# Two-stream modulated trunk: HGRN, S5, gMLP and convolution mixers, then MLP

A Trainium2 kernel in Tile, and a series of changes to it. Each change is traced through the code, then its result is given.

The kernel normalises and modulates blocks of context and latent tokens, runs their mixers and then an MLP, keeping most activations with channels on partitions. Weights and activations are split into `hi` and `lo` parts, and TensorE sums three products per tile in PSUM (`gemm_cm`, `gemm_tm`). `hgrn_local` builds each 128-token score matrix `at` level by level, while `s5_lat` runs two scans per group on VectorE between two rotations. Python generators such as `hgrn_local`, `s5_lat` and `ada_late` are stepped in turn so that engines overlap. Tile pools with tags and `bufs` hand out the slots, and Tile derives the waits between conflicting accesses from the reads and writes of each tile.

## The inputs

The reference program's inputs, by name, type and shape:

~~~text
x_prompt: float32 [1, 256, 1024]
x_sample: float32 [1, 2048, 1024]
state_hgrn: float32 [1, 1, 2, 4, 64, 64]
state_s5_re: float32 [1, 1, 2, 16, 64]
state_s5_im: float32 [1, 1, 2, 16, 64]
c: float32 [1, 1024]
c_ctx: float32 [1024]
norm1_g: float32 [1, 1024]
norm2_g: float32 [1, 1024]
ada_w: float32 [1, 1024, 6144]
ada_b: float32 [1, 6144]
w_in: float32 [1, 1024, 2560]
conv_w: float32 [1, 31, 256]
conv_b: float32 [1, 256]
conv_ln_g: float32 [1, 256]
conv_ln_b: float32 [1, 256]
gmlp_norm_g: float32 [1, 256]
gmlp_ws: float32 [1, 4, 128, 128]
gmlp_bs: float32 [1, 4, 128]
hgrn_lb_logits: float32 [2, 1, 256]
hgrn_norm_g: float32 [1, 256]
s5_a_re: float32 [1, 2, 16, 64]
s5_a_im: float32 [1, 2, 16, 64]
s5_log_dt: float32 [1, 2, 16]
s5_b_re: float32 [1, 2, 16, 64, 16]
s5_b_im: float32 [1, 2, 16, 64, 16]
s5_c_re: float32 [1, 2, 16, 16, 64]
s5_c_im: float32 [1, 2, 16, 16, 64]
s5_d: float32 [1, 256]
s5_glu_w: float32 [1, 256, 256]
s5_glu_b: float32 [1, 256]
w_out: float32 [1, 1024, 1024]
mlp_w1: float32 [1, 1024, 4096]
mlp_w2: float32 [1, 4096, 1024]
final_norm_g: float32 [1024]
~~~

## The kernel

This version passes the check below. Parts that the changes do not touch are left out, as marked.

~~~python
import math
from contextlib import ExitStack
import numpy as np
import concourse.bass as bass
import concourse.tile as tile
from concourse import mybir
from concourse._compat import with_exitstack
F32 = mybir.dt.float32
F32R = mybir.dt.float32r
I32 = mybir.dt.int32
AF = mybir.ActivationFunctionType
ALU = mybir.AluOpType
AX = mybir.AxisListType
PSUM = bass.MemoryType.PSUM
DRAM = bass.MemoryType.DRAM
D_MODEL = 1024
GW = 256
GRID_W = 64
EPS = 1e-6
F_MIN = 1e-30
CONV_K = 31
PAD = 15
HEADS = 4
DK = 64
S5G = 16
S5L = 8
CTX = 256
LAT = 2048
TOK = CTX + LAT
JC = CTX // S5L
JL = LAT // S5L
J = JC + JL
CH = 128
NCH = TOK // CH
TWO_PI = 2.0 * math.pi
BLOCKS = [(0, 256, 0)] + [(256 + 512 * i, 512, 1) for i in range(4)]
DEFER = (1, 3)
AHEAD = 2
X0 = 3132
ROT = ((0, 1, 2, 3), (0, 1))
P1_ORDER = [1, 2, 3, 4, 0]
class Carve:
    def __init__(self, tile_):
        self.t, self.end, self.tags, self.n = tile_, 0, {}, {}
    def tile(self, shape, dt, tag, name, bufs=1):
        size = int(np.prod(shape[1:]))
        if tag not in self.tags:
            self.tags[tag] = (self.end, size)
            self.end += size * bufs
        at, most = self.tags[tag]
        i = self.n[tag] = (self.n.get(tag, -1) + 1) % bufs
        assert size <= most and self.end <= self.t.shape[1]
        v = self.t[:, at + i * most:at + i * most + size]
        if len(shape) > 2:
            v = v.rearrange("p (a b) -> p a b", a=shape[1])
        return v
@with_exitstack
def trunk_kernel(ctx, tc, I, O):
    nc = tc.nc
    V, A, G, PE, SP = nc.vector, nc.scalar, nc.gpsimd, nc.tensor, nc.sync
    dram = ctx.enter_context(tc.tile_pool(name="dram", bufs=1, space=DRAM))
    cst = ctx.enter_context(tc.tile_pool(name="cst", bufs=1))
    wts = ctx.enter_context(tc.tile_pool(name="wts", bufs=1))
    act = ctx.enter_context(tc.tile_pool(name="act", bufs=1))
    psums = {}
    uid = [0]
    def nm(s):
        uid[0] += 1
        return f"{s}_{uid[0]}"
    def pg():
        return psums["g"].tile([128, 512], F32, tag="pg", name=nm("pg"))
    def pa():
        return psums["a"].tile([128, 512], F32, tag="pa", name=nm("pa"))
    def pb():
        return psums["b"].tile([128, 512], F32, tag="pb", name=nm("pb"))
    def pdd():
        return psums["d"].tile([128, 512], F32, tag="pd", name=nm("pd"))
    def psc():
        return psums["s"].tile([128, 1024], F32, tag="ps", name=nm("psc"))
    def f32(ap):
        return ap.bitcast(F32)
    def const(name, shape, src, dt=F32, pool=None, q=None):
        t = (pool or cst).tile(shape, dt, tag=name, name=name)
        (q or SP).dma_start(t, src)
        return t
    s5p = cst.tile([128, 3, 16], F32, tag="s5p", name="s5p")
# ... lines 87 to 93 left out
    ones = cst.tile([128, 128], F32, tag="ones", name="ones")
    V.memset(ones, 1.0)
    hones = cst.tile([128, 128], F32, tag="hones", name="hones")
# ... lines 97 to 99 left out
    hind = cst.tile([128, 2], F32, tag="hind", name="hind")
    V.tensor_copy(hind, hones[:, 0:128:64])
    epsb = cst.tile([128, 1], F32, tag="epsb", name="epsb")
    V.memset(epsb, EPS)
    lb = cst.tile([128, 4], F32, tag="lb", name="lb")
    omlb = cst.tile([128, 4], F32, tag="omlb", name="omlb")
    lbt = cst.tile([128, 4], F32, tag="lbt", name="lbt")
# ... lines 107 to 114 left out
    def wtile():
        return wts.tile([128, 2, 1024], F32R, tag="whl", name=nm("whl"), bufs=4)
    def split_unit(raw, pool_only, w=1024, every=3, t=None):
        t = t or wtile()
        hi, lo = t[:, 0, :], t[:, 1, :]
        A.activation(hi[:, :w], raw[:, :w], AF.Copy)
        nlo[0] += 1
        if pool_only or nlo[0] % every == 0:
            for h_ in (slice(0, 512), slice(512, w)):
                G.tensor_tensor(lo[:, h_], raw[:, h_], f32(hi[:, h_]), ALU.subtract)
        else:
            V.tensor_tensor(lo[:, :w], raw[:, :w], f32(hi[:, :w]), ALU.subtract)
        return hi, lo
    def load_unit(src, pool_only=True, every=3):
        raw = wts.tile([128, 1024], F32, tag="wraw", name=nm("wraw"), bufs=3)
        SP.dma_start(raw, src)
        return split_unit(raw, pool_only, every=every)
    kept = {}
    def kept_unit(name, i, pool_only=True, every=3, keep=True):
        t = wtile()
        if (name, i) in kept:
            SP.dma_start(f32(t), f32(kept[name, i]))
            return t[:, 0, :], t[:, 1, :]
        raw = wts.tile([128, 1024], F32, tag="wraw", name=nm("wraw"), bufs=3)
        SP.dma_start(raw, I[name][i])
        split_unit(raw, pool_only, every=every, t=t)
        kept[name, i] = dt_(f"{name}_hl{i}", [128, 2, 1024], F32R)
        SP.dma_start(f32(kept[name, i]), f32(t))
        return t[:, 0, :], t[:, 1, :]
    def gemm_cm(ps, n, unit, hs, ts=None):
        ts = ts or slice(0, n)
        hi, lo = unit
        for k in range(8):
            wh, wl = hi[:, k * 128:(k + 1) * 128], lo[:, k * 128:(k + 1) * 128]
            xh, xl = hs[k]
            PE.matmul(ps[:, :n], wh, xh[:, ts], start=k == 0, stop=False)
            PE.matmul(ps[:, :n], wh, xl[:, ts], start=False, stop=False)
            PE.matmul(ps[:, :n], wl, xh[:, ts], start=False, stop=k == 7)
    csil = cst.tile([128, 8, 2], F32, tag="csil", name="csil")
    A.activation(csil, cond, AF.Sigmoid)
    V.tensor_tensor(csil, csil, cond, ALU.mult)
    adaT = cst.tile([128, 48, 2], F32, tag="adaT", name="adaT")
    gs1 = cst.tile([128, 2, 8], F32, tag="gs1", name="gs1")
    gs2 = cst.tile([128, 2, 8], F32, tag="gs2", name="gs2")
    def dt_(name, shape, dt=F32):
        return dram.tile(shape, dt, tag=name, name=name)
    NB = len(BLOCKS)
# ... lines 162 to 172 left out
    def xblock(pool, b, bufs=1, w=None, halves=1, engs=None, pos=False):
        t0, n, _ = BLOCKS[b]
        x8 = pool.tile([128, 8, w or n], F32, tag="x8", name=nm("x8"), bufs=bufs)
        for h_ in range(halves):
            ks = slice(h_ * 8 // halves, (h_ + 1) * 8 // halves)
            SP.dma_start(x8[:, ks, :n], I["xT"][:, t0:t0 + n].rearrange("(k p) t -> p k t", p=128)[:, ks])
            if pos and h_ == 0:
                SP.dma_start(posr, I["pos_r"])
                SP.dma_start(posc, I["pos_c"])
        if b > 0:
            r0 = (t0 - CTX) // GRID_W
            nr = n // GRID_W
            for k in range(8):
                v = x8[:, k, :n].rearrange("p (r c) -> p r c", c=GRID_W)
                if k < 4:
                    p_ = posr[:, k, r0:r0 + nr].unsqueeze(2).to_broadcast([128, nr, GRID_W])
                else:
                    p_ = posc[:, k - 4, :].unsqueeze(1).to_broadcast([128, nr, GRID_W])
                (engs or (G, V))[k % len(engs or (G, V))].tensor_tensor(v, v, p_, ALU.add)
        return x8
    def rms_rstd(pool, x8, n, eng=None, ps=None, cols=False):
        acc = None
        for k in range(8):
            sq = pool.tile([128, x8.shape[2]], F32, tag="sq", name=nm("sq"), bufs=2)
            A.activation(sq[:, :n], x8[:, k, :n], AF.Square)
            if acc is None:
                acc = sq
            else:
                (eng or G).tensor_tensor(acc[:, :n], acc[:, :n], sq[:, :n], ALU.add)
        ps = ps or pa()
        if cols:
            return rstd_cols(acc, n, 1.0 / D_MODEL, ps)
        PE.matmul(ps[:, :n], ones, acc[:, :n], start=True, stop=True)
        return rstd_of(ps, n, 1.0 / D_MODEL)
    def rstd_sums(sq, n, ps, heads=1):
        ind = hind if heads > 1 else ones[:, 0:1]
        for i in range(n // 128):
            PE.matmul(ps[:, i * heads:(i + 1) * heads], sq[:, i * 128:(i + 1) * 128], ind, start=True, stop=True)
    def rstd_rows(n, scale, ps, heads=1, in_place=False, sums=None):
        m = n // 128
        r = act.tile([128, 8], F32, tag="rcol", name=nm("rcol"), bufs=2)[:, :m * heads]
# ... lines 214 to 222 left out
        rstd = act.tile([128, 512], F32, tag="rstd", name=nm("rstd"), bufs=2)
        A.activation(rstd[:, :n], ps[:, :n], AF.Copy)
        return rstd
    def rstd_cols(sq, n, scale, ps, heads=1, in_place=False):
        rstd_sums(sq, n, ps, heads=heads)
        return rstd_rows(n, scale, ps, heads, in_place)
    def rstd_of(ps, n, scale, in_place=False):
        A.activation(ps[:, :n], ps[:, :n], AF.Sqrt, bias=epsb, scale=scale)
        rstd = ps if in_place else act.tile([128, 512], F32, tag="rstd", name=nm("rstd"), bufs=2)
        V.reciprocal(rstd[:, :n], ps[:, :n])
        return rstd
    def hl(pool, w=512):
        hi = pool.tile([128, w], F32R, tag="hi", name=nm("hi"))
        lo = pool.tile([128, w], F32R, tag="lo", name=nm("lo"))
        return hi, lo
    def modulate1(pool, hpool, x8, n, rstd, gain, shift, k, w=512, t=None):
        if t is None:
            t = pool.tile([128, w], F32, tag="hm", name=nm("hm"), bufs=2)
        V.scalar_tensor_tensor(t[:, :n], x8[:, k, :n], gain[:, k:k + 1], rstd[:, :n], ALU.mult, ALU.mult)
        hi, lo = hl(hpool, w)
        A.activation(hi[:, :n], t[:, :n], AF.Identity, bias=shift[:, k:k + 1])
        V.scalar_tensor_tensor(lo[:, :n], t[:, :n], shift[:, k:k + 1], f32(hi[:, :n]), ALU.add, ALU.subtract)
        return hi, lo
    def modulate(pool, hpool, x8, n, rstd, gain, shift, w=512, hms=None):
        return [modulate1(pool, hpool, x8, n, rstd, gain, shift, k, w, hms and hms[k % 2]) for k in range(8)]
    rt8 = cst.tile([128, 16], F32, tag="rt8", name="rt8")
    def s5_pack(pk):
        cut = lambda o, k: pk[:, 16 * o:16 * o + 16 * k]
        pw = {q: (cut(2 + i, 1), cut(3 + i, 1)) for i, q in ((0, 1), (2, 2), (4, 4))}
        pb = [cut(8 + 16 * i, 16).rearrange("p (g n) -> p g n", g=16) for i in range(2)]
        pc = [cut(40 + 16 * i, 16).rearrange("p (g n) -> p g n", g=16) for i in range(2)]
        return cut(0, 1), cut(1, 1), pw, pb, pc
    def cmul(eng, o, a, b, tmp):
        eng.tensor_tensor(o[0], a[0], b[0], ALU.mult)
        eng.tensor_tensor(tmp, a[1], b[1], ALU.mult)
        eng.tensor_tensor(o[0], o[0], tmp, ALU.subtract)
        eng.tensor_tensor(o[1], a[0], b[1], ALU.mult)
        eng.tensor_tensor(tmp, a[1], b[0], ALU.mult)
        eng.tensor_tensor(o[1], o[1], tmp, ALU.add)
    def s5_small(sp):
        def sm(tag, shape=(128, 16)):
            return sp.tile(list(shape), F32, tag=tag, name=nm(tag))
# ... lines 265 to 267 left out
        def tt(o, a, b, op):
            V.tensor_tensor(o, a, b, op)
# ... lines 270 to 288 left out
        MAGIC = 12582912.0
# ... lines 290 to 299 left out
        def sincos(si, co, cm1, r):
            A.activation(si, r, AF.Sin)
            A.activation(cm1, r, AF.Sin, scale=0.5)
            V.scalar_tensor_tensor(cm1, cm1, -2.0, cm1, ALU.mult, ALU.mult)
            V.tensor_scalar(co, cm1, 1.0, None, ALU.add)
# ... lines 305 to 330 left out
        def csq(o, a):
            tt(o[0], a[0], a[0], ALU.mult)
            tt(t1, a[1], a[1], ALU.mult)
            tt(o[0], o[0], t1, ALU.subtract)
            V.scalar_tensor_tensor(o[1], a[0], 2.0, a[1], ALU.mult, ALU.mult)
# ... lines 336 to 355 left out
    def s5_tables(sp, scr, small):
        def sm(tag, shape=(128, 16)):
            return sp.tile(list(shape), F32, tag=tag, name=nm(tag))
# ... lines 359 to 389 left out
        for q in range(4):
# ... lines 391 to 403 left out
            for ri in range(2):
# ... lines 405 to 407 left out
                ps = psums["t" if q < 2 else "u"].tile([128, 512], F32, tag="pt", name=nm("pt"))
# ... lines 409 to 426 left out
            ps = psums["t" if q < 2 else "u"].tile([128, 512], F32, tag="pt", name=nm("pt"))
# ... lines 428 to 438 left out
    def s5_kernels():
        for s in range(8):
            SP.dma_start(tabD[:, 16 * s:16 * s + 16, 0:128].rearrange("g c f -> c g f"),
                         kdD[:, :, 7 - s:15 - s, :].rearrange("c g d o -> c g (d o)"))
    def ada_late(ap_):
        c32 = cond32(ap_)
        for q in range(16):
            aws = []
            for r in range(2):
                aw = ap_.tile([128, 4, 256], F32, tag="awt", name=nm("awt"), bufs=2)
                SP.dma_start(aw, I["ada_w1"][q, :, 4 * r:4 * r + 4, :])
                aws.append(aw)
            ada_unit(pb(), aws, c32, ap_, slice(16 + 2 * q, 18 + 2 * q))
            if q == 11:
                for c in range(2):
                    V.scalar_tensor_tensor(gs2[:, c, :], adaT[:, 32:40, c], 1.0, n2g, ALU.add, ALU.mult)
            yield
    tot = cst.tile([128, 4, NCH], F32, tag="tot", name="tot")
    def pass1_save(b, hs):
        n = BLOCKS[b][1]
        if b != P1_ORDER[-1]:
            for k in range(8):
                SP.dma_start(f32(hD[b][0, :, k, :]), f32(hs[k][0][:, :n]))
                SP.dma_start(f32(hD[b][1, :, k, :]), f32(hs[k][1][:, :n]))
    def pass1_h(b, xp, hp, pre):
        t0, n, c = BLOCKS[b]
        x8, rstd = pre
        hs = modulate(xp, hp, x8, n, rstd, gs1[:, c, :], adaT[:, 0:8, c])
        pass1_save(b, hs)
        return hs
    def pass1_x(b, xp):
        x8 = xblock(xp, b, w=512, halves=4)
        return x8, rms_rstd(xp, x8, BLOCKS[b][1], V)
    def gemm_tm(ps, w, xs, wh, wl, first, last):
        xh, xl = xs
        PE.matmul(ps[:, :w], xh, wh, start=first, stop=False)
        PE.matmul(ps[:, :w], xl, wh, start=False, stop=False)
        PE.matmul(ps[:, :w], xh, wl, start=False, stop=last)
    def t_out(b, i, ps, vt, p1):
        A.activation(vt[:, i, :], ps[:, 0:256], AF.Copy)
        st = p1.tile([128, 256], F32, tag="st", name=nm("st"), bufs=2)
# ... lines 480 to 483 left out
    def vt_tile(p1):
        return p1.tile([128, 4, 256], F32, tag="vt", name=nm("vt"), bufs=2)
    def q_out(b, ps, p1):
        n = BLOCKS[b][1]
        qn = p1.tile([128, 512], F32, tag="qn", name=nm("qn"))
        A.activation(qn[:, :n], ps[:, :n], AF.Sigmoid)
        V.tensor_tensor(qn[:, :n], ps[:, :n], qn[:, :n], ALU.mult)
        return qn
    def f_tile(p1):
        return p1.tile([128, 1024], F32, tag="f", name=nm("f"), bufs=2)
    def f_out(b, h, ps, f):
        n = BLOCKS[b][1]
        v = f[:, (h % 2) * n:(h % 2 + 1) * n]
        A.activation(v, ps[:, :n], AF.Sigmoid)
        A.activation(v, v, AF.Identity, bias=lb[:, h:h + 1], scale=omlb[:, h:h + 1])
    def pass1_t(b, hs, p1):
        us = [kept_unit("w_p1t", i) for i in range(4)]
        vt = vt_tile(p1)
        for i in range(BLOCKS[b][1] // CH):
            ps = pg()
            for k in range(8):
                wh, wl = (x[:, (k % 2) * 512:(k % 2) * 512 + 512] for x in us[k // 2])
                gemm_tm(ps, 512, [x[:, i * 128:(i + 1) * 128] for x in hs[k]], wh, wl, k == 0, k == 7)
            t_out(b, i, ps, vt, p1)
        return vt
    def pass1_g(b, pair, hs, p1):
        n = BLOCKS[b][1]
        ps = pg()
        gemm_cm(ps, n, kept_unit("w_p1c", 3 * pair), hs)
        qn = q_out(b, ps, p1)
        f = f_tile(p1)
        for hh in range(2):
            ps = pg()
            gemm_cm(ps, n, kept_unit("w_p1c", 3 * pair + 1 + hh), hs)
            f_out(b, 2 * pair + hh, ps, f)
        return qn, f
    def cond32(rpool):
        c32 = rpool.tile([128, 8, 32], F32, tag="c32", name=nm("c32"))
        G.memset(c32, 0.0)
        G.tensor_copy(c32[:, :, 0:2], csil)
        return c32
    def ada_unit(pt, aws, c32, rpool, blocks):
        for r in range(2):
            for j in range(4):
                PE.matmul(pt[32 * j:32 * j + 32, 0:256], c32[:, 4 * r + j, :], aws[r][:, j, :],
                          start=r == 0, stop=r == 1)
        row = rpool.tile([128, 256], F32, tag="row", name=nm("row"))
        A.activation(row, pt[:, 0:256], AF.Copy)
        for j in range(2):
            PE.matmul(pt[:, 256 + 2 * j:258 + 2 * j], row[:, j * 128:(j + 1) * 128], sel, start=True, stop=True)
        V.tensor_tensor(adaT[:, blocks, :], pt[:, 256:260].rearrange("p (j c) -> p j c", j=2),
                        adab[:, blocks].unsqueeze(2).to_broadcast([128, 2, 2]), ALU.add)
    def first_block(b, adap, xp, hp, p1):
        t0, n, c = BLOCKS[b]
        m = n // CH
        w = 512 + 2 * 128
        def load(k):
            aw = adap.tile([128, 8, 256], F32, tag="aw", name=nm("aw"), bufs=2)
            SP.dma_start(aw, I["ada_w0"][k])
            raw = wts.tile([128, 1024], F32, tag="wraw", name=nm("wraw"), bufs=3)
            SP.dma_start(raw[:, 0:512], I["w_p1t"][k // 2][:, (k % 2) * 512:(k % 2) * 512 + 512])
            SP.dma_start(raw[:, 512:w].rearrange("p (u f) -> p u f", u=2),
                         I["w_p1c"][0:2, :, k * 128:(k + 1) * 128].rearrange("u p f -> p u f"))
            return aw, raw
        c32 = cond32(adap)
        x8 = xblock(xp, b, w=512, halves=4, engs=(V, G, V), pos=True)
        loads = [load(k) for k in range(4)]
        yield
        ps = pg()
        for k in range(0, 8, 2):
            sq = [xp.tile([128, 512], F32, tag=tag, name=nm("sq"), bufs=2) for tag in ("sq", "hm")]
            for i in range(2):
                A.activation(sq[i][:, :n], x8[:, k + i, :n], AF.Square)
            V.tensor_tensor(sq[0][:, :n], sq[0][:, :n], sq[1][:, :n], ALU.add)
            PE.matmul(ps[:, :n], ones, sq[0][:, :n], start=k == 0, stop=k == 6)
        rstd = rstd_of(ps, n, 1.0 / D_MODEL)
        yield
        pts, pcs = None, None
        hs, ws_ = [], []
        def ready(k):
            aw, raw = loads[k]
            ada_unit(pa(), (aw[:, 0:4], aw[:, 4:8]), c32, adap, slice(k, k + 9, 8))
            V.scalar_tensor_tensor(gs1[:, :, k], adaT[:, 8 + k, :], 1.0, n1g[:, k:k + 1].to_broadcast([128, 2]),
                                   ALU.add, ALU.mult)
            hs.append(modulate1(xp, hp, x8, n, rstd, gs1[:, c, :], adaT[:, 0:8, c], k))
            ws_.append(split_unit(raw, True, w))
        ready(0)
        for k in range(8):
            if k < 7:
                ready(k + 1)
            hi, lo = ws_[k]
            if k == 0:
                pts = [psums["w"].tile([128, 512], F32, tag="pw", name=nm("pw")) for _ in range(m - 1)] + [pg()]
                pcs = [pg(), pg()]
            for i in range(m):
                gemm_tm(pts[i], 512, [x[:, i * 128:(i + 1) * 128] for x in hs[k]], hi[:, 0:512], lo[:, 0:512],
                        k == 0, k == 7)
            for i in range(2):
                ws = slice(512 + 128 * i, 640 + 128 * i)
                PE.matmul(pcs[i][:, :n], hi[:, ws], hs[k][0][:, :n], start=k == 0, stop=False)
                PE.matmul(pcs[i][:, :n], hi[:, ws], hs[k][1][:, :n], start=False, stop=False)
                PE.matmul(pcs[i][:, :n], lo[:, ws], hs[k][0][:, :n], start=False, stop=k == 7)
            if k + 4 < 8:
                loads.append(load(k + 4))
        state0.append((b, pts, pcs, hs, p1))
    state0 = []
    def first_out():
# ... lines 591 to 599 left out
        ps = pg()
        gemm_cm(ps, n, kept_unit("w_p1c", 2), hs)
        f_out(b, 1, ps, f)
        first.extend((hs, vt, (qn, f)))
    first = []
    def hgrn_local(b, pair, qn, f, vt, p1, qz, Sx, masks_):
        t0, n, c = BLOCKS[b]
        n2 = 2 * n
        m = n // CH
        m2 = 2 * m
        c0 = t0 // CH
        def w(tag):
            return p1.tile([128, 1024], F32, tag=tag, name=nm(tag), bufs=2)
        kt, q, at = w("kt"), w("q"), w("at")
        f = f[:, :n2]
        for hh in range(2):
            for d in range(2):
                SP.dma_start(q[64 * d:64 * d + 64, hh * n:(hh + 1) * n], qn[hh * 64:hh * 64 + 64, :n])
        G.tensor_scalar(kt[:, :n2], f, -1.0, 1.0, ALU.mult, ALU.add)
        V.tensor_scalar(f, f, F_MIN, None, ALU.max)
        sc = psc()
        for i in range(m2):
            s_ = slice(i * 128, i * 128 + 128)
            PE.matmul(sc[:, s_], kt[:, s_], q[:, s_], start=True, stop=True)
        V.tensor_tensor(q[:, :n2], q[:, :n2], f, ALU.mult)
        A.activation(at[:, :n2], sc[:, :n2], AF.Copy)
        yield
        tcur = f
        tnx = p1.tile([128, 768], F32, tag="tnx", name=nm("tnx"), bufs=2)
        a3 = at[:, :n2].rearrange("p (m t) -> p m t", t=128)
        for lv in range(7):
            cs = 1 << lv
            mm = n2 // (2 * cs)
            def v4(t, lo_, hi_, half):
                return t[lo_:hi_, :n2].rearrange("p (m two c) -> p m two c", two=2, c=cs)[:, :, half, :]
            tv = tcur.rearrange("p (m two) -> p m two", two=2)
            def tb(lo_, hi_, half):
                return tv[lo_:hi_, :, half:half + 1].to_broadcast([64, mm, cs])
            if lv < len(qz):
                z = qz[lv]
            else:
                z = p1.tile([128, 1024], F32, tag="qzr", name=nm("qzr"), bufs=2)
# ... lines 642 to 644 left out
            A.activation(v4(z, 64, 128, 0), v4(q, 64, 128, 0), AF.Copy)
            sc = psc()
            hm = mm // 2
            for hh in range(2):
                for i in range(hh * m, hh * m + m):
                    s_ = slice(i * 128, i * 128 + 128)
                    PE.matmul(sc[:, s_], kt[:, s_], z[:, s_], start=True, stop=True)
                hs_ = slice(hh * hm, hh * hm + hm)
                for eng, lo_, hi_, half in ((V, 0, 64, 0), (G, 64, 128, 1)):
                    kv = v4(kt, lo_, hi_, half)[:, hs_, :]
                    eng.tensor_tensor(kv, kv, tb(lo_, hi_, 1 - half)[:, hs_, :], ALU.mult)
            V.tensor_tensor(v4(q, 0, 64, 1), v4(q, 0, 64, 1), tb(0, 64, 0), ALU.mult)
            V.tensor_tensor(v4(q, 64, 128, 0), v4(q, 64, 128, 0), tb(64, 128, 1), ALU.mult)
            if lv == 6:
                V.tensor_tensor(tot[:, 2 * pair:2 * pair + 2, c0:c0 + m],
                                tv[:, :, 0].rearrange("p (h m) -> p h m", h=2),
                                tv[:, :, 1].rearrange("p (h m) -> p h m", h=2), ALU.mult)
            else:
                nxt = tnx[:, 512 * (lv % 2):512 * (lv % 2) + mm]
                V.tensor_tensor(nxt, tv[:, :, 0], tv[:, :, 1], ALU.mult)
                tcur = nxt
            s3 = sc[:, :n2].rearrange("p (m t) -> p m t", t=128)
            if lv >= 5:
                for o_ in range(0, 128, cs):
                    x_ = o_ ^ cs
                    A.activation(a3[o_:o_ + cs, :, x_:x_ + cs], s3[o_:o_ + cs, :, x_:x_ + cs], AF.Copy)
            else:
                V.copy_predicated(a3, masks_[:, lv, :].unsqueeze(1).to_broadcast([128, m2, 128]), s3)
            yield
        SP.dma_start(qD[b][:, 2 * pair:2 * pair + 2, :], q[:, :n2].rearrange("p (h t) -> p h t", h=2))
        pt = psc()
        for i in range(m2):
            PE.transpose(pt[:, i * 128:i * 128 + 128], kt[:, i * 128:i * 128 + 128], ident)
        A.activation(kt[:, :n2], pt[:, :n2], AF.Copy)
        po = psc()
        for i in range(m):
            for hh in range(2):
                h = 2 * pair + hh
                PE.matmul(po[hh * 64:hh * 64 + 64, i * 128:i * 128 + 128], vt[:, i, h * 64:h * 64 + 64],
                          at[:, hh * n + i * 128:hh * n + i * 128 + 128], start=True, stop=True)
        ol = at
        A.activation(ol[:, :n], po[:, :n], AF.Copy)
        SP.dma_start(oD[b][:, pair, :], ol[:, :n])
        for hh in range(2):
            h = 2 * pair + hh
            for i in range(m):
                o_ = 512 + (hh * m + i) * 64
                PE.matmul(po[:, o_:o_ + 64], kt[:, hh * n + i * 128:hh * n + i * 128 + 128],
                          vt[:, i, h * 64:h * 64 + 64], start=True, stop=True)
# ... lines 694 to 719 left out
    def s5_io(sp):
        s0 = sp.tile([128, 2, 16], F32, tag="s0", name="s0")
        SP.dma_start(s0[:, 0, :], I["state_s5_re"])
        SP.dma_start(s0[:, 1, :], I["state_s5_im"])
        return s0
    def s5_ctx(sp, phc, rtc):
        def w(tag):
            return sp.tile([128, 16, JC], F32, tag=tag, name=nm(tag))
        u = w("u")
        pu = pdd()
        for q in range(4):
            zc = sp.tile([JC, 8, 64], F32, tag="zc", name=nm("zc"), bufs=2)
            SP.dma_start(zc, s5uD[0][:, 64 * q:64 * q + 64].rearrange("(j s) c -> j s c", s=8))
            uc = sp.tile([JC, 4, 128], F32, tag="uc", name=nm("uc"))
# ... lines 734 to 740 left out
        for q in range(4):
            ta = sp.tile([128, 4, 256], F32, tag="ta", name=nm("ta"), bufs=2)
# ... lines 743 to 753 left out
        yield
        def rot(eng, a):
            m = [w(f"m{i}") for i in range(4)]
            for o, x, y_ in ((m[0], a[0], phc[0]), (m[1], a[1], phc[1]), (m[2], a[1], phc[0]), (m[3], a[0], phc[1])):
                eng.tensor_tensor(o, x, y_, ALU.mult)
            return m
# ... lines 760 to 769 left out
        so = sp.tile([128, 2, 16], F32, tag="so", name="so")
# ... lines 771 to 782 left out
        for q in range(4):
            tb = sp.tile([128, 4, 384], F32, tag="tb", name=nm("tb"), bufs=2)
# ... lines 785 to 790 left out
        for qh in range(2):
            yc = sp.tile([128, 4, 256], F32, tag="ta", name=nm("yc"), bufs=2)
# ... lines 793 to 800 left out
    def s5_lat(sp, s0):
        pk = sp.tile([128, 72 * 16], F32, tag="pk", name="pk2")
        SP.dma_start(pk, smD)
        _, _, _, pb, pc = s5_pack(pk)
        for q in range(4):
            cs = slice(64 * q, 64 * q + 64)
            zl = sp.tile([128, 2, 8, 64], F32, tag="zl", name=nm("zl"))
            for a in range(2):
                SP.dma_start(zl[:, a], s5uD[1][1024 * a:1024 * a + 1024, cs].rearrange("(j s) c -> j s c", s=8))
            ul = sp.tile([128, 2, 4, 128], F32, tag="ul", name=nm("ul"))
# ... lines 811 to 813 left out
            yl = sp.tile([128, 2, 8, 64], F32, tag="yl", name=nm("yl"))
            for gq in range(4):
                g = 4 * q + gq
                def w(tag, bufs=2):
                    return sp.tile([128, JL], F32, tag=tag, name=nm(tag), bufs=bufs)
                tab = sp.tile([128, 640], F32, tag="tab", name=nm("tab"), bufs=2)
                SP.dma_start(tab, tabD[g])
                ph = sp.tile([128, 2, JL], F32, tag="ph", name=nm("ph"), bufs=2)
                v = [ph[:, ri, :].rearrange("p (a b) -> p a b", a=16) for ri in range(2)]
                cmul(G, v, [x[:, g, :].unsqueeze(1).to_broadcast([128, 16, 16]) for x in pb],
                     [x[:, g, :].unsqueeze(2).to_broadcast([128, 16, 16]) for x in pc],
                     sp.tile([128, 16, 16], F32, tag="tC", name=nm("tC")))
# ... lines 826 to 834 left out
                d2 = sp.tile([128, 2, JL], F32, tag="d", name=nm("d"), bufs=2)
# ... lines 836 to 839 left out
                def rot(a, dve):
                    m = [w(f"m{i}", 1 if i < 3 else 2) for i in range(4)]
                    for i, (x, y_) in enumerate(((0, pr), (1, pi), (1, pr), (0, pi))):
                        (V if i in dve else G).tensor_tensor(m[i], a[:, x, :], y_, ALU.mult)
                    return m
                m = rot(d2, ROT[0])
                V.tensor_tensor(m[0], m[0], m[1], ALU.add)
                V.tensor_tensor(m[2], m[2], m[3], ALU.subtract)
                gg = sp.tile([128, 2, JL], F32, tag="d", name=nm("gg"), bufs=2)
                for ri in range(2):
                    V.tensor_tensor_scan(gg[:, ri, :], rt8[:, g:g + 1].to_broadcast([128, JL]), m[2 * ri],
                                         s0[:, ri, g:g + 1], ALU.mult, ALU.add)
                m = rot(gg, ROT[1])
                hh = sp.tile([128, 2, JL], F32, tag="hh", name=nm("hh"), bufs=2)
                e = JL - 1
                V.tensor_copy(hh[0:64, :, 0], s0[0:64, :, g])
                V.tensor_copy(hh[64:128, :, e], s0[64:128, :, g])
                for ri, (x, y_, op) in enumerate(((m[0], m[1], ALU.subtract), (m[2], m[3], ALU.add))):
                    V.tensor_tensor(hh[0:64, ri, 1:JL], x[0:64, 0:e], y_[0:64, 0:e], op)
                    V.tensor_tensor(hh[64:128, ri, 0:e][:, ::-1], x[64:128, 0:e], y_[64:128, 0:e], op)
                ps = pdd()
                for a in range(2):
                    as_ = slice(128 * a, 128 * a + 128)
                    PE.matmul(ps[:, as_], u[:, as_], tab[:, 0:128], start=True, stop=False)
                    PE.matmul(ps[:, as_], hh[:, 0, as_], tab[:, 384:512], start=False, stop=False)
                    PE.matmul(ps[:, as_], hh[:, 1, as_], tab[:, 512:640], start=False, stop=True)
                A.activation(yl[:, :, :, 16 * gq:16 * gq + 16],
                             ps[:, :JL].rearrange("j (a s c) -> j a s c", a=2, s=8), AF.Copy)
                yield
            for a in range(2):
                SP.dma_start(s5yD[1][1024 * a:1024 * a + 1024, cs].rearrange("(j s) c -> j s c", s=8), yl[:, a])
    def s5_out(b, sp):
        t0, n, _ = BLOCKS[b]
        yt = sp.tile([128, n // 128, 256], F32, tag="ytk", name=nm("ytk"))
        src = s5yD[0] if b == 0 else s5yD[1][t0 - CTX:t0 - CTX + n]
        SP.dma_start(yt[:, :n // 128, :], src.rearrange("(i p) c -> p i c", p=128))
        yc = []
        for hf in range(2):
            ps = pb()
            for i in range(n // 128):
                PE.transpose(ps[:, i * 128:(i + 1) * 128], yt[:, i, hf * 128:(hf + 1) * 128], ident)
            y = sp.tile([128, n], F32, tag=f"yo{hf}", name=nm("yo"))
            A.activation(y[:, :n], ps[:, :n], AF.Copy)
            t = sp.tile([128, n], F32, tag="gt", name=nm("gt"))
            A.activation(t[:, :n], ps[:, :n], AF.Square)
            c_ = 2.0 * math.sqrt(2.0 / math.pi)
            V.tensor_scalar(t[:, :n], t[:, :n], c_ * 0.044715, c_, ALU.mult, ALU.add)
            V.tensor_tensor(t[:, :n], t[:, :n], y[:, :n], ALU.mult)
            A.activation(t[:, :n], t[:, :n], AF.Sigmoid)
            V.tensor_tensor(y[:, :n], y[:, :n], t[:, :n], ALU.mult)
            yc.append(y)
        for hf in range(2):
            ps = pb()
            for k in range(2):
                PE.matmul(ps[:, :n], gluw[:, k, hf * 128:hf * 128 + 128], yc[k][:, :n], start=k == 0, stop=k == 1)
            sg = sp.tile([128, n], F32, tag="gt", name=nm("sgd"))
            A.activation(sg[:, :n], ps[:, :n], AF.Sigmoid, bias=glub[:, hf:hf + 1])
            V.tensor_tensor(sg[:, :n], sg[:, :n], yc[hf][:, :n], ALU.mult)
            SP.dma_start(mixD[b][:, 6 + hf, :], sg[:, :n])
    def pass2(b, p2, hp, hs, Sx, gates, gmg, gmw, gmb):
# ... lines 900 to 902 left out
        if hs is None:
            hs = []
            for k in range(8):
                hi, lo = hl(hp)
                SP.dma_start(f32(hi[:, :n]), f32(hD[b][0, :, k, :]))
                SP.dma_start(f32(lo[:, :n]), f32(hD[b][1, :, k, :]))
                hs.append((hi, lo))
        def w(tag, bufs=1):
            return p2.tile([128, 512], F32, tag=tag, name=nm(tag), bufs=bufs)
# ... lines 912 to 921 left out
            yield
        us = [kept_unit("w_p2t", i, False, 2) for i in range(2)]
        vraw = p2.tile([128, 4, 256], F32, tag="vraw", name=nm("vraw"), bufs=1)
        sr = p2.tile([128, 8], F32, tag="sr", name=nm("sr"))
        ssq, rs = sr[:, 0:4], sr[:, 4:8]
        for i in range(m):
            ps = pg()
# ... lines 929 to 937 left out
        yield
        A.activation(rs[:, :m], ssq[:, :m], AF.Sqrt, bias=epsb, scale=1.0 / GW)
        V.reciprocal(rs[:, :m], rs[:, :m])
        for i in range(m):
# ... lines 942 to 968 left out
    def hgrn_out(b, pair, p2, sg, Sx):
# ... lines 970 to 972 left out
        def w(tag, bufs=1):
            return p2.tile([128, 512], F32, tag=tag, name=nm(tag), bufs=bufs)
# ... lines 975 to 993 left out
    def conv(b, p2):
        t0, n, c = BLOCKS[b]
        u2 = p2.tile([128, 2, n + 2 * PAD], F32, tag="u2", name=nm("u2"), bufs=1)
# ... lines 997 to 1005 left out
        def w(tag, bufs=1):
            return p2.tile([128, n], F32, tag=tag, name=nm(tag), bufs=bufs)
# ... lines 1008 to 1033 left out
    def tmp(p3, n):
        return p3.tile([128, n], F32, tag="t", name=nm("t"), bufs=4)
    def mix_out(b, p3, hp, tick, sqp=None, w=None):
        t0, n, c = BLOCKS[b]
        x8 = xblock(p3, b, p3_bufs[n])
        hs = []
        for k in range(8):
            mx = tmp(p3, n)
            SP.dma_start(mx, mixD[b][:, k, :])
            hi, lo = hl(hp, w or n)
            A.activation(hi[:, :n], mx, AF.Copy)
            V.tensor_tensor(lo[:, :n], mx, f32(hi[:, :n]), ALU.subtract)
            hs.append((hi, lo))
        for o in range(8):
            ps = pg()
            gemm_cm(ps, n, load_unit(I["w_out"][o], False, 3 if b == 0 else 3), hs)
            V.scalar_tensor_tensor(x8[:, o, :n], ps[:, :n], adaT[:, 16 + o, c:c + 1], x8[:, o, :n],
                                   ALU.mult, ALU.add)
            tick()
        return x8, rms_rstd(sqp or p3, x8, n, V if sqp else G, cols=b == 0)
    def mlp_in(b, x8, rstd, p3, hp, hms=None):
        n, c = BLOCKS[b][1:]
        return modulate(p3, hp, x8, n, rstd, gs2[:, c, :], adaT[:, 24:32, c], n, hms)
    def mlp_up(b, quart, h2, p3, hp, tick):
        n = BLOCKS[b][1]
        fs = []
        for f in range(8):
            ps = pg()
            gemm_cm(ps, n, load_unit(I["mlp_w1"][8 * quart + f], False, 3 if b == 0 else 3), h2)
            r = tmp(p3, n)
            A.activation(r, ps[:, :n], AF.Relu)
            V.tensor_tensor(r, r, r, ALU.mult)
            hi, lo = hl(hp, n)
            A.activation(hi, r, AF.Copy)
            V.tensor_tensor(lo, r, f32(hi), ALU.subtract)
            fs.append((hi, lo))
            tick()
        return fs
# ... lines 1072 to 1093 left out
    posr = cst.tile([128, 4, 32], F32, tag="posr", name="posr")
    posc = cst.tile([128, 4, 64], F32, tag="posc", name="posc")
    n2g = cst.tile([128, 8], F32, tag="n2g", name="n2g")
    fng = cst.tile([128, 8], F32, tag="fng", name="fng")
    cvw = cst.tile([128, 2, 31], F32, tag="cvw", name="cvw")
    cvb = cst.tile([128, 2], F32, tag="cvb", name="cvb")
    lng = cst.tile([128, 2], F32, tag="lng", name="lng")
    lnb = cst.tile([128, 2], F32, tag="lnb", name="lnb")
    hgg = cst.tile([128, 2], F32, tag="hgg", name="hgg")
    glub = cst.tile([128, 2], F32, tag="glub", name="glub")
# ... lines 1104 to 1113 left out
    def pool(stack, name, bufs=1, side="left"):
        return stack.enter_context(tc.tile_pool(name=name, bufs=bufs, side=side))
    def psum(stack, **banks):
        for key, n in banks.items():
            psums[key] = stack.enter_context(tc.tile_pool(name=nm("ps" + key), bufs=n, space=PSUM))
    def run(gen):
        for _ in gen:
            pass
    def step(gen, k=1):
        for _ in range(k):
            next(gen, None)
    psum(ctx, g=3, a=1)
    e2 = ExitStack()
    spool = pool(e2, "spool", side="right")
    scr = spool.tile([128, 2, 2304], F32, tag="Sl", name="scr")
    hp = None
    with ExitStack() as e1:
        p1a = pool(e1, "p1a")
        es = ExitStack()
        s5s = pool(es, "s5s")
        s5t = pool(es, "s5t")
        psum(es, t=1)
        with ExitStack() as ea:
            psum(ea, w=3)
            adap = pool(ea, "adap")
            hp = pool(e2, "hp", 8, side="right")
            ex = ExitStack()
            xp = pool(ex, "xp", side="right")
            start = first_block(P1_ORDER[0], adap, xp, hp, p1a)
            step(start, 1)
            small = s5_small(s5s)
# ... lines 1145 to 1153 left out
        psum(e1, s=2)
        Sx = [spool.tile([128, 4, 4, 64], F32, tag="Sc", name="Sc"),
              spool.tile([128, 4, LAT // CH + 2, 64], F32, tag="Sl", name="Sl")]
        pre = pass1_x(P1_ORDER[1], xp)
        state = [hs, vt, pre]
        def prep(i):
            b, pair = P1_ORDER[i // 2], i % 2
            if i == 0:
                g_ = gates
            else:
                if pair == 0:
                    state[1] = pass1_t(b, state[0], p1a)
                g_ = pass1_g(b, pair, state[0], p1a)
            vt = state[1]
            if pair == 1 and i // 2 + 1 < NB:
                state[0] = pass1_h(P1_ORDER[i // 2 + 1], xp, hp, state[2])
                if i // 2 + 2 < NB:
                    state[2] = pass1_x(P1_ORDER[i // 2 + 2], xp)
                else:
                    ex.close()
            return g_ + (vt,)
        ready = [prep(0), prep(1)]
        p1 = pool(e1, "p1")
        masks_ = const("masks", [128, 5, 128], I["masks"], I32, p1, SP)
        qz = [p1.tile([128, 1024], F32, tag=f"qz{lv}", name=f"qz{lv}") for lv in range(3)]
        for z in qz:
            G.memset(z, 0.0)
        prev = None
        for i in range(2 * NB):
            cur = hgrn_local(P1_ORDER[i // 2], i % 2, *ready[i], p1, qz, Sx, masks_)
            for _ in range(5):
                step(cur)
# ... lines 1186 to 1190 left out
            if i + 2 < 2 * NB:
                ready.append(prep(i + 2))
        run(prev)
        hs = state[0]
        p2 = pool(e2, "p2", side="right")
        gm = [const("gmg", [128, 256], I["gmlp_norm_g"], F32, p2, SP),
              const("gmw", [128, 4, 128], I["gmlp_ws"], F32, p2, SP),
              const("gmb", [128, 2, 128], I["gmlp_bs"], F32, p2, SP)]
# ... lines 1199 to 1211 left out
    def x0():
        return Carve(x0p.tile([128, X0], F32, tag="x0", name=nm("x0")))
    gluw = lcst.tile([128, 2, 256], F32, tag="gluw", name="gluw")
# ... lines 1215 to 1218 left out
    phc = sk.tile([128, 2, 16, JC], F32, tag="phc", name="phc")
    SP.dma_start(phc.rearrange("p r g j -> p (r g j)"), phcD)
    phc = [phc[:, 0], phc[:, 1]]
    rtc = sk.tile([128, 16, JC], F32, tag="rtc", name="rtc")
# ... lines 1223 to 1249 left out
    def tick():
        nt[0] += 1
        if nt[0] % 3 == 0:
            step(s5)
            step(late)
    def none():
        pass
    class Sq:
        def tile(self, shape, dt, tag, name, bufs):
            return p2.tile([128, 512], F32, tag="uv", name=name, bufs=2)
    x8, rstd = mix_out(0, x0(), hp, tick, Sq(), 512)
    e2.close()
    e4 = ExitStack()
    h30 = pool(e4, "h30", 19, side="right")
    p30 = pool(e4, "p30", side="right")
    cv1 = pool(e4, "cv1", side="right")
    hms = cv1.tile([128, 2, 512 + 2 * PAD], F32, tag="u2", name="hms")
    h2 = mlp_in(0, x8, rstd, p30, h30, [hms[:, i, 0:256] for i in range(2)])
# ... lines 1268 to 1272 left out
    e3.close()
    e5 = ExitStack()
    psum(e5, b=4)
    p3 = pool(e5, "p3")
    with ExitStack() as e:
        s5_out(1, pool(e, "so1"))
    h3a = pool(e5, "h3a", 9)
    fs = mlp_up(0, 3, h2, p30, h30, none)
    nxt = mix_out(1, p3, h3a, none)
    nxt = nxt[0], mlp_in(1, *nxt, p3, h3a)
    mlp_down(0, 3, fs, x8, none)
    final(0, x8, p30)
    e4.close()
    h3b = pool(e5, "h3b", 11, side="right")
    so = pool(e5, "so", side="right")
    for b in range(1, NB):
        x8, h2 = nxt
# ... lines 1290 to 1309 left out
def _layout(x):
    f = np.float32
    c = {}
    A = lambda n: np.asarray(x[n])
# ... lines 1314 to 1316 left out
    def chan(v, k):
        return v.reshape(k, 128).T
# ... lines 1319 to 1326 left out
    def unit(cols):
        return cols.reshape(8, 128, 128).transpose(1, 0, 2).reshape(128, 1024)
# ... lines 1329 to 1359 left out
    c["sel"] = np.tile(np.eye(32, 2, dtype=f), (4, 1))
# ... lines 1361 to 1366 left out
    def table(n):
        a = np.arange(n, dtype=f)[:, None] * freq
        v = np.concatenate([np.sin(a), np.cos(a)], 1).T
        return v.reshape(4, 128, n).transpose(1, 0, 2)
# ... lines 1371 to 1373 left out
_OUTS = {"yT": (1024, TOK), "hgrn": (128, 4, 64), "s5_re": (128, 16), "s5_im": (128, 16)}
def kernel(**inputs):
# ... lines 1376 to 1380 left out
    for name, a in laid.items():
        arrays[f"in_{name}_dram"] = a
        I[name] = nc.dram_tensor(f"in_{name}_dram", a.shape, mybir.dt.from_np(a.dtype), kind="ExternalInput").ap()
    for name, shape in _OUTS.items():
        O[name] = nc.dram_tensor(f"out_{name}_dram", shape, F32, kind="ExternalOutput").ap()
# ... lines 1386 to 1395 left out
~~~

## The check

Each version is built for the chip and then run in the instruction-level simulator with its race detector on. The run must end, and the outputs must be finite and agree with the reference within bounds. A version can fail by a data race (a PSUM bank conflict among them), a semaphore race, a deadlock, NaN or inf, wrong values, a read of memory that it has not written, or a refusal by the build. The simulator fills memory that was never written with NaN and refuses most reads of bytes that still belong to an earlier tile. Tile gives a tile its slot at its first write; tiles of one tag take their slots in the order in which the code first writes them, while other ready work may be reordered; a deadlock over slots is found when the kernel is built.

## Change 1, to the kernel above

~~~diff
--- before.py
+++ after.py
@@ -617,12 +617,18 @@
                 SP.dma_start(q[64 * d:64 * d + 64, hh * n:(hh + 1) * n], qn[hh * 64:hh * 64 + 64, :n])
         G.tensor_scalar(kt[:, :n2], f, -1.0, 1.0, ALU.mult, ALU.add)
         V.tensor_scalar(f, f, F_MIN, None, ALU.max)
+        al = p1.tile([128, 256], F32, tag="al", name=nm("al"), bufs=2)
+        def score(sc, i, z, c, x):
+            for j in range(128 // c):
+                s_, t_ = (slice(i * 128 + c * r, i * 128 + c * r + c) for r in (j, j ^ x))
+                PE.matmul(sc[c * j:c * j + c, c * i:c * i + c], kt[:, s_], z[:, t_], start=True, stop=True)
+        def blocks(sc, c):
+            return sc[:, :c * m2].rearrange("p (m t) -> p m t", t=c)
         sc = psc()
         for i in range(m2):
-            s_ = slice(i * 128, i * 128 + 128)
-            PE.matmul(sc[:, s_], kt[:, s_], q[:, s_], start=True, stop=True)
+            score(sc, i, q, 32, 0)
         V.tensor_tensor(q[:, :n2], q[:, :n2], f, ALU.mult)
-        A.activation(at[:, :n2], sc[:, :n2], AF.Copy)
+        A.activation(al[:, :32 * m2], sc[:, :32 * m2], AF.Copy)
         yield
         tcur = f
         tnx = p1.tile([128, 768], F32, tag="tnx", name=nm("tnx"), bufs=2)
@@ -647,8 +653,7 @@
             hm = mm // 2
             for hh in range(2):
                 for i in range(hh * m, hh * m + m):
-                    s_ = slice(i * 128, i * 128 + 128)
-                    PE.matmul(sc[:, s_], kt[:, s_], z[:, s_], start=True, stop=True)
+                    score(sc, i, z, max(32, cs), lv >= 5)
                 hs_ = slice(hh * hm, hh * hm + hm)
                 for eng, lo_, hi_, half in ((V, 0, 64, 0), (G, 64, 128, 1)):
                     kv = v4(kt, lo_, hi_, half)[:, hs_, :]
@@ -663,13 +668,16 @@
                 nxt = tnx[:, 512 * (lv % 2):512 * (lv % 2) + mm]
                 V.tensor_tensor(nxt, tv[:, :, 0], tv[:, :, 1], ALU.mult)
                 tcur = nxt
-            s3 = sc[:, :n2].rearrange("p (m t) -> p m t", t=128)
             if lv >= 5:
                 for o_ in range(0, 128, cs):
                     x_ = o_ ^ cs
-                    A.activation(a3[o_:o_ + cs, :, x_:x_ + cs], s3[o_:o_ + cs, :, x_:x_ + cs], AF.Copy)
+                    A.activation(a3[o_:o_ + cs, :, x_:x_ + cs], blocks(sc, cs)[o_:o_ + cs], AF.Copy)
             else:
-                V.copy_predicated(a3, masks_[:, lv, :].unsqueeze(1).to_broadcast([128, m2, 128]), s3)
+                V.copy_predicated(blocks(al, 32), masks_[:, lv, :].unsqueeze(1).to_broadcast([128, m2, 32]),
+                                  blocks(sc, 32))
+            if lv == 4:
+                for o_ in range(0, 128, 32):
+                    A.activation(a3[o_:o_ + 32, :, o_:o_ + 32], blocks(al, 32)[o_:o_ + 32], AF.Copy)
             yield
         SP.dma_start(qD[b][:, 2 * pair:2 * pair + 2, :], q[:, :n2].rearrange("p (h t) -> p h t", h=2))
         pt = psc()
@@ -1123,6 +1131,8 @@
         for _ in range(k):
             next(gen, None)
     psum(ctx, g=3, a=1)
+    edge = pool(ctx, "edge", side="right").tile([128, 8], F32, tag="edge", name="edge")
+    G.memset(edge, 0.0)
     e2 = ExitStack()
     spool = pool(e2, "spool", side="right")
     scr = spool.tile([128, 2, 2304], F32, tag="Sl", name="scr")
@@ -1174,7 +1184,9 @@
             return g_ + (vt,)
         ready = [prep(0), prep(1)]
         p1 = pool(e1, "p1")
-        masks_ = const("masks", [128, 5, 128], I["masks"], I32, p1, SP)
+        masks_ = p1.tile([128, 5, 32], I32, tag="masks", name="masks")
+        for o_ in range(0, 128, 32):
+            SP.dma_start(masks_[o_:o_ + 32], I["masks"][o_:o_ + 32, :, o_:o_ + 32])
         qz = [p1.tile([128, 1024], F32, tag=f"qz{lv}", name=f"qz{lv}") for lv in range(3)]
         for z in qz:
             G.memset(z, 0.0)
@@ -1276,6 +1288,8 @@
     p3 = pool(e5, "p3")
     with ExitStack() as e:
         s5_out(1, pool(e, "so1"))
+    pad = pool(e5, "pad").tile([128, 112], F32, tag="pad", name="pad")
+    G.memset(pad, 0.0)
     h3a = pool(e5, "h3a", 9)
     fs = mlp_up(0, 3, h2, p30, h30, none)
     nxt = mix_out(1, p3, h3a, none)
~~~

The change computes the `hgrn_local` scores only in the 32- or 64-wide blocks each level needs, packs them in `sc`, gathers the diagonal blocks in `al`, narrows `masks_`, and adds `edge` and `pad`. Two things are to be checked: whether every block of `at` is written before the matmuls into `po` read it, and whether each `blocks(sc, c)` view matches the layout `score` wrote.

View each 128 by 128 chunk of `at` as sixteen blocks of 32 by 32. At `lv == 4` ScalarE copies `al` into `a3[o_:o_ + 32, :, o_:o_ + 32]`, the four diagonal blocks. At `lv` 5 `x_ = o_ ^ 32` gives four more, and at `lv` 6 two 64 by 64 blocks give the last eight. All copies span every `m2` chunk and stand before the `po` matmuls, which Tile makes wait for them. So `at` is fully written. The narrow `masks_` loses nothing, because levels 5 and 6 overwrite every block off the diagonal.

`score` puts key block `j` of chunk `i`, against query block `j ^ x`, at rows `c * j` and columns `c * i`. `blocks(sc, c)` reads chunk `i`, element `t` at column `c * i + t`, the same place. Levels 0 to 4 use `c` 32 and `x` 0, and `masks_` rows from `o_` hold mask columns from `o_`, which is the diagonal pairing. Levels 5 and 6 use `x` 1, matching `x_ = o_ ^ cs`. With `m2` at most 8, `al` needs 256 columns and `sc` 512. Every product has `start=True, stop=True`, so nothing accumulates across blocks.

Verdict: it passes the check.

Result: the version passed the check.

## Change 2, on top of change 1

~~~diff
--- before.py
+++ after.py
@@ -448,7 +448,7 @@
                 aw = ap_.tile([128, 4, 256], F32, tag="awt", name=nm("awt"), bufs=2)
                 SP.dma_start(aw, I["ada_w1"][q, :, 4 * r:4 * r + 4, :])
                 aws.append(aw)
-            ada_unit(pb(), aws, c32, ap_, slice(16 + 2 * q, 18 + 2 * q))
+            ada_unit(pb(), aws, c32, ap_, slice(16 + 2 * q, 18 + 2 * q), A)
             if q == 11:
                 for c in range(2):
                     V.scalar_tensor_tensor(gs2[:, c, :], adaT[:, 32:40, c], 1.0, n2g, ALU.add, ALU.mult)
@@ -522,7 +522,7 @@
         G.memset(c32, 0.0)
         G.tensor_copy(c32[:, :, 0:2], csil)
         return c32
-    def ada_unit(pt, aws, c32, rpool, blocks):
+    def ada_unit(pt, aws, c32, rpool, blocks, eng=None):
         for r in range(2):
             for j in range(4):
                 PE.matmul(pt[32 * j:32 * j + 32, 0:256], c32[:, 4 * r + j, :], aws[r][:, j, :],
@@ -531,6 +531,10 @@
         A.activation(row, pt[:, 0:256], AF.Copy)
         for j in range(2):
             PE.matmul(pt[:, 256 + 2 * j:258 + 2 * j], row[:, j * 128:(j + 1) * 128], sel, start=True, stop=True)
+        if eng is A:
+            for j, o in enumerate(range(blocks.start, blocks.stop)):
+                A.activation(adaT[:, o, :], pt[:, 256 + 2 * j:258 + 2 * j], AF.Identity, bias=adab[:, o:o + 1])
+            return
         V.tensor_tensor(adaT[:, blocks, :], pt[:, 256:260].rearrange("p (j c) -> p j c", j=2),
                         adab[:, blocks].unsqueeze(2).to_broadcast([128, 2, 2]), ALU.add)
     def first_block(b, adap, xp, hp, p1):
@@ -858,13 +862,14 @@
                     V.tensor_tensor_scan(gg[:, ri, :], rt8[:, g:g + 1].to_broadcast([128, JL]), m[2 * ri],
                                          s0[:, ri, g:g + 1], ALU.mult, ALU.add)
                 m = rot(gg, ROT[1])
+                sq = sp.tile([128, 2, JL], F32, tag="d", name=nm("sq"), bufs=2)
                 hh = sp.tile([128, 2, JL], F32, tag="hh", name=nm("hh"), bufs=2)
                 e = JL - 1
-                V.tensor_copy(hh[0:64, :, 0], s0[0:64, :, g])
-                V.tensor_copy(hh[64:128, :, e], s0[64:128, :, g])
+                A.activation(sq[:, :, 0], s0[:, :, g], AF.Copy)
                 for ri, (x, y_, op) in enumerate(((m[0], m[1], ALU.subtract), (m[2], m[3], ALU.add))):
-                    V.tensor_tensor(hh[0:64, ri, 1:JL], x[0:64, 0:e], y_[0:64, 0:e], op)
-                    V.tensor_tensor(hh[64:128, ri, 0:e][:, ::-1], x[64:128, 0:e], y_[64:128, 0:e], op)
+                    V.tensor_tensor(sq[:, ri, 1:JL], x[:, 0:e], y_[:, 0:e], op)
+                A.activation(hh[0:64], sq[0:64], AF.Copy)
+                A.activation(hh[64:128], sq[64:128, :, ::-1], AF.Copy)
                 ps = pdd()
                 for a in range(2):
                     as_ = slice(128 * a, 128 * a + 128)
@@ -930,7 +935,7 @@
             yield
         us = [kept_unit("w_p2t", i, False, 2) for i in range(2)]
         vraw = p2.tile([128, 4, 256], F32, tag="vraw", name=nm("vraw"), bufs=1)
-        sr = p2.tile([128, 8], F32, tag="sr", name=nm("sr"))
+        sr = p2.tile([128, 16], F32, tag="sr", name=nm("sr"))
         ssq, rs = sr[:, 0:4], sr[:, 4:8]
         for i in range(m):
             ps = pg()
~~~

The change moves the bias add of `ada_late` to ScalarE, builds the shifted S5 states in a tile `sq` before two ScalarE copies into `hh`, and widens `sr`. Two things are to be checked: whether `sq` can take a slot of tag `d` without displacing live `d2` or `gg` data, and whether the reversed copy gives `hh[64:128]` the same element order as before.

Each `gq` trip now asks tag `d` for three tiles, `d2`, `gg` and `sq`, with `bufs=2`. `d2` is last read by the four products of `rot(d2, ROT[0])`, which precede the scans that write `gg`. For its slot `sq` therefore waits for those products and then takes the slot of `d2`, while `gg` keeps the other. `gg` is last read by `rot(gg, ROT[1])`, before the first write of `sq`, so the next `d2` can take its slot. The next `gg` can take the slot of `sq` once the two copies of `sq` into `hh` are done. Each wait points to earlier code, so no circle forms and no live data is displaced.

`JL` is 256 and `e` is 255. `sq` holds the initial state in column 0 and result `k` in column `1 + k`, so all 256 columns are written. `sq[64:128, :, ::-1]` places column `e - t` at `hh` column `t`: the state lands in column 255 and result `k` in column `254 - k`. The replaced lines wrote the state to column `e` and result `k` through `0:e` reversed, which is also `254 - k`. Partitions 0 to 63 are copied straight. In `ada_unit`, ScalarE adds `adab[:, o:o + 1]` to the same two columns of `pt` as the VectorE add did.

Verdict: it passes the check.

Result: the version passed the check.

## Change 3, on top of change 1

~~~diff
--- before.py
+++ after.py
@@ -653,7 +653,8 @@
             hm = mm // 2
             for hh in range(2):
                 for i in range(hh * m, hh * m + m):
-                    score(sc, i, z, max(32, cs), lv >= 5)
+                    s_ = slice(i * 128, i * 128 + 128)
+                    PE.matmul(sc[:, s_], kt[:, s_], z[:, s_], start=True, stop=True)
                 hs_ = slice(hh * hm, hh * hm + hm)
                 for eng, lo_, hi_, half in ((V, 0, 64, 0), (G, 64, 128, 1)):
                     kv = v4(kt, lo_, hi_, half)[:, hs_, :]
@@ -930,7 +931,7 @@
             yield
         us = [kept_unit("w_p2t", i, False, 2) for i in range(2)]
         vraw = p2.tile([128, 4, 256], F32, tag="vraw", name=nm("vraw"), bufs=1)
-        sr = p2.tile([128, 8], F32, tag="sr", name=nm("sr"))
+        sr = p2.tile([128, 16], F32, tag="sr", name=nm("sr"))
         ssq, rs = sr[:, 0:4], sr[:, 4:8]
         for i in range(m):
             ps = pg()
~~~

The change makes the per-level matmuls in `hgrn_local` write full 128-column products into `sc` again, leaving the first score and the later reads as they are, and widens `sr`. Two things are to be checked: whether `ssq` and `rs` still name the intended columns of `sr`, and whether `blocks(sc, c)` selects the columns of `sc` where the wanted blocks now lie.

`sr` is now 16 columns wide, while `ssq` is still `sr[:, 0:4]` and `rs` still `sr[:, 4:8]`. The square root and the reciprocal use those slices, and columns 8 to 15 have no reader, so this place holds.

The level matmuls write chunk `i` at `s_`, columns `128 * i` to `128 * i + 127` of `sc`. Row block `j` of that chunk has its diagonal product at columns `128 * i + 32 * j`. `blocks(sc, 32)` still reads chunk `i` at column `32 * i`, which now holds query block `i % 4` of chunk `i // 4`. At levels 0 to 4 that is the wanted block only for `i` 0 and `j` 0. At level 5, which wants block `j ^ 1`, it is right only for `i` 0 and `j` 1. At level 6, `64 * i` holds half `i % 2` of chunk `i // 2`, again right only there.

Every column read has been written, so the wrong scores are finite. They enter `al` and `at`, then `po`, `oD` and the token outputs. The chunk state products use `kt` and `vt` without `at`, and the printed S5 code reads none of these scores, so the state outputs stay right while the token outputs are wrong.

Verdict: it gives wrong values.

Result: the version gave wrong values.

~~~text
output 0 (1, 256, 1024): relative error 1.046e-01 (under 2e-2 is asked for); farthest at (0, 255, 863): -8.509299278259277 for 3.0554957389831543
output 1 (1, 2048, 1024): relative error 6.150e-02 (under 2e-2 is asked for); farthest at (0, 223, 957): -26.663402557373047 for -16.8778018951416
output 2 (1, 1, 2, 4, 64, 64): relative error 2.432e-06 (under 2e-2 is asked for); farthest at (0, 0, 0, 0, 37, 40): 1.5346715450286865 for 1.5346839427947998
output 3 (1, 1, 2, 16, 64): relative error 1.127e-05 (under 2e-2 is asked for); farthest at (0, 0, 1, 0, 38): -0.010078052058815956 for -0.010081807151436806
output 4 (1, 1, 2, 16, 64): relative error 1.136e-05 (under 2e-2 is asked for); farthest at (0, 0, 1, 0, 60): 0.007663701195269823 for 0.007658813148736954
~~~
